# A change to a kernel

A Trainium2 kernel in raw Bass. Each change is traced through the code before it is run; then its result is given, and at the end why.

## The inputs

From the reference program:

~~~python
D_MODEL = 1024
BATCH = 1
SEQ = 512
DEPTH = 2
CHUNK = 64
N_EVEN = (DEPTH + 1) // 2
N_ODD = DEPTH // 2
EPS = 1e-6
POOL_WIDTH = D_MODEL // 2
POOL_WINDOWS = (2, 4, 8, 16)
POOL_N_GROUPS = len(POOL_WINDOWS)
POOL_GROUP = POOL_WIDTH // POOL_N_GROUPS
ATT_HEAD_DIM = 64
ATT_HEADS = (D_MODEL // 2) // ATT_HEAD_DIM
ATT_WIDTH = ATT_HEADS * ATT_HEAD_DIM
ATT_PREV_CHUNKS = 8
REL_CLIP = 256
MIX_IN = POOL_WIDTH + 3 * ATT_WIDTH
MIX_OUT = POOL_WIDTH + ATT_WIDTH
SSM_EXPAND = 2
SSM_D_INNER = SSM_EXPAND * D_MODEL
SSM_HEAD_DIM = 64
SSM_HEADS = SSM_D_INNER // SSM_HEAD_DIM
SSM_GROUPS = 8
SSM_HEADS_PER_GROUP = SSM_HEADS // SSM_GROUPS
SSM_D_STATE = 128
SSM_D_CONV = 4
SSM_CONV_DIM = SSM_D_INNER + 2 * SSM_GROUPS * SSM_D_STATE
SSM_IN = SSM_D_INNER + SSM_CONV_DIM + SSM_HEADS
DT_MIN = 0.001
DT_MAX = 0.1
MOE_GROUPS = 4
MOE_EXPERTS_PER_GROUP = 8
MOE_EXPERTS = MOE_GROUPS * MOE_EXPERTS_PER_GROUP
MOE_TOP_K = 2
MOE_D_FF = D_MODEL // 8
N_EVEN_2 = (DEPTH + 1) // 2
def setup_inputs(seed=0):
    out = dict(first_inputs(seed))
    for name, value in second_inputs(seed + 1).items():
        if name != "x":
            out[name + "_2"] = value
    return out
def setup_inputs(seed=0):
    import zlib
    import numpy as np
    out = dict(_drawn_inputs(seed))
    spreads = {}
    factors = {'pool_scale': 3.438,
     'rel_bias': 4.537,
     'ssm_conv_b': 5.634,
     'ssm_norm_w': 2.728,
     'moe_b_group': 6.864,
     'moe_b_expert': 6.677,
     'ev_q_norm_2': 8.0,
     'ev_k_norm_2': 8.0,
     'ev_v_norm_2': 3.865,
     'od_a_re_2': 64.0,
     'od_log_dt_2': 18.171,
     'od_b_re_2': 29.136,
     'od_b_im_2': 28.168,
     'od_c_re_2': 29.672,
     'od_c_im_2': 29.168,
     'ffn_conv_b_2': 3.437,
     'od_a_im_2': 6.325}
    for name, (base, spread) in spreads.items():
        noise = np.random.default_rng([zlib.crc32(name.encode()), seed]).standard_normal(out[name].shape)
        drawn = base * np.exp(spread * noise) if base else spread * noise
        out[name] = __import__('jax').numpy.asarray(drawn.astype(out[name].dtype))
    for name, factor in factors.items():
        out[name] = (out[name] * factor).astype(out[name].dtype)
    return out
~~~

## The kernel

This version passes the check below. Parts that the changes do not touch are left out, as marked.

~~~python
from contextlib import ExitStack
import concourse.bass as bass
from concourse import mybir
F32 = mybir.dt.float32
F32R = mybir.dt.float32r
I32 = mybir.dt.int32
ACT = mybir.ActivationFunctionType
ALU = mybir.AluOpType
AX = mybir.AxisListType
P = 128
SEQ = 512
D = 1024
KD = D // P
NT = SEQ // P
# ... lines 15 to 19 left out
HD = 64
REL_CLIP = 256
SSM_G = 8
SSM_H = 32
SSM_INNER = 2048
EXPERTS = 32
# ... lines 26 to 33 left out
S5_P = 64
S5_C = 16
S5_TILES = 32
S5_L = 4
S5_N = SEQ // S5_L
S5_LOW, S5_HIGH = 16, 8
# ... lines 40 to 50 left out
    def step(self, name, units=0, pairs=0, banks=0):
        self.u[name], self.p[name], self.b[name] = self.unit, self.pair, self.bank
        self.unit += units
        self.pair += pairs
        self.bank += banks
def make_plan():
    plan = Plan()
# ... lines 58 to 112 left out
class Engine:
    def __init__(self, eng, chain):
        self.e, self.chain = eng, chain
# ... lines 116 to 118 left out
    def wait(self, sem, events=1):
        entry = self._entry(sem)
        entry[0] += events
        self.e.wait_ge(sem, entry[1] + entry[0])
# ... lines 123 to 127 left out
    def link(self, ins):
        ins.then_inc(self.chain, 1)
        self.wait(self.chain)
    def loop(self, times, per):
        return Loop(self, times, per)
class Loop:
    def __init__(self, engine, times, per):
        self.engine, self.times, self.per = engine, times, per
# ... lines 136 to 139 left out
        for sem, n in self.per.items():
# ... lines 141 to 153 left out
def column_vectors(t):
    rows = [
# ... lines 156 to 175 left out
def bcast(ap, dim, n):
    shape = list(ap.shape)
    return ap.unsqueeze(dim).broadcast_to(shape[:dim] + [n] + shape[dim:])
def build(nc, t, out):
    plan = make_plan()
    ctx = ExitStack()
    def sem(name):
        return ctx.enter_context(nc.semaphore(name))
    def sb(name, shape, dt=F32, where=None):
        return (where or ctx).enter_context(nc.sbuf_tensor(name, shape, dt))
    X = sb("X", [P, KD, SEQ])
    HH = sb("HH", [P, KD, SEQ], F32R)
# ... lines 188 to 190 left out
    HF = sb("HF", [P, KD, SEQ])
# ... lines 192 to 194 left out
    rows, col_at, n_cols = column_vectors(t)
# ... lines 196 to 221 left out
    A_REV = sb("A_REV", [P, 2, S5_L, S5_TILES])
# ... lines 223 to 233 left out
    def region():
        return ExitStack()
# ... lines 236 to 261 left out
    r2 = region()
# ... lines 263 to 266 left out
    XG = sb("XG", [P, 2, D], F32, r)
    OG = sb("OG", [P, 2, D], F32, r)
    GH = sb("GH", [P, 2, KD, P], F32R, r)
    GL = sb("GL", [P, 2, KD, P], F32R, r)
# ... lines 271 to 303 left out
    r2 = region()
# ... lines 305 to 334 left out
    VR = sb("VR", [P, 16], F32, r)
# ... lines 336 to 341 left out
    r.close()
    r = region()
# ... lines 344 to 348 left out
    PGATE = sb("PGATE", [P, KD, SEQ], F32, r)
    r.close()
    r = region()
# ... lines 352 to 362 stand in the diff
    W3 = sb("W3", [P, 2, 4, P], F32, r)
    U4 = sb("U4", [P, 2, 4, S5_N], F32, r)
    FIRST = sb("FIRST", [P, S5_N], F32, r)
    Y4 = sb("Y4", [P, 4, S5_N], F32, r)
# ... lines 367 to 376 stand in the diff
    EARLY_GAP = sb("EARLY_GAP", [P, 40960 // 4], F32, r)
    r2 = region()
    BB_PR = sb("BB_PR", [P, 4, S5_TILES, S5_C], F32, r2)
    r2.close()
    r2 = region()
    ANGLE = sb("ANGLE", [P, 2, S5_TILES, S5_IDX], F32, r2)
    r2.close()
    V1_GAP = sb("V1_GAP", [P, 2048], F32, r)
    BRAW = sb("BRAW", [P, 2, S5_TILES, S5_C], F32, r)
    BB_NEW = sb("BB_NEW", [P, 2, S5_TILES, S5_C], F32, r)
# ... lines 387 to 402 left out
    shift_dram = nc.dram_tensor("shift_scratch", (2, D), F32, kind="Internal").ap()
    y_dram = nc.dram_tensor("y_scratch", (2 * SEQ, D), F32, kind="Internal").ap()
    w1x_dram = nc.dram_tensor("s5_w1x_scratch", (KD, P, 1024), F32, kind="Internal").ap()
    turn_dram = nc.dram_tensor("s5_turn_scratch", (KD, P, 1024), F32, kind="Internal").ap()
    bb_dram = nc.dram_tensor("s5_bb_scratch", (P, 2 * S5_TILES * S5_C), F32, kind="Internal").ap()
    tab_dram = nc.dram_tensor("s5_tab_scratch", (P, 2 * S5_TILES * S5_IDX), F32, kind="Internal").ap()
# ... lines 409 to 414 left out
    bank_ready = sem("bank_ready")
    bank_free = [sem(f"bank_free{i}") for i in range(4)]
    consts_ready = sem("consts_ready")
    dve_chain, act_chain, pool_chain = sem("dve_chain"), sem("act_chain"), sem("pool_chain")
# ... lines 419 to 424 left out
    sq_ready, sq_used, var_ready, root_ready = sem("sq_ready"), sem("sq_used"), sem("var_ready"), sem("root_ready")
    pre_ready, hi_ready, h_ready = sem("pre_ready"), sem("hi_ready"), sem("h_ready")
# ... lines 427 to 444 left out
    def unit_channels(pe, u, pair, xh, xl, tiles, first=True, last=True, off=0):
# ... lines 446 to 453 left out
    def first_unit(pe, u, pair, h, off=0):
        s = u % 2
        pe.e.wait_ge(split_ready, off + (u + 1))
        for k in range(KD):
            pe.e.wait_ge(h_ready, h + k + 1)
# ... lines 459 to 475 left out
        for tt in range(NT):
# ... lines 477 to 503 left out
        for name, first, n in (("ada", 0, 2), ("ada_mixin", 2, 4), ("ada_norm1", 9, 3)):
# ... lines 505 to 545 left out
    def load_unit(sp, first, second, off=0, u=None):
# ... lines 547 to 552 left out
        for src, dst in (first, second):
            sp.dma_start(dst(RAW[:, s, :]), src).then_inc(landed[s], 16)
    def block_unit(w, c0, rows=KD, row0=0):
        h = rows // 2
        view = w.rearrange("(k p) n -> p k n", p=P)
        part = lambda a, b: (view[:, row0 + a:row0 + b, bass.ds(c0, 256)] if not isinstance(c0, int)
                             else view[:, row0 + a:row0 + b, c0:c0 + 256],
                             lambda raw: raw[:, a * 256:b * 256].rearrange("p (k n) -> p k n", n=256))
        return part(0, h), part(h, rows)
    def paired_unit(w1, c1, w2, c2):
        def part(w, c, m):
            cols = slice(c, c + P) if isinstance(c, int) else bass.ds(c, P)
            return (w.rearrange("(k p) n -> p k n", p=P)[:, :, cols],
# ... lines 566 to 572 stand in the diff
        mix_in, mix_out = t["mix_w_in"][0], t["mix_w_out"][0]
        def ada(first, last):
            for n in range(first, last):
                slot, uses, before = ada_place(n)
                if before is not None:
                    sp.wait_ge(ada_used, before + 1)
                q, j = n // 4, n % 4
                src = t["ada_w"][q // 6].rearrange("(k p) n -> p k n", p=P)[:, 2 * j:2 * j + 2, (q % 6) * D:(q % 6) * D + D]
                sp.dma_start(ada_piece(slot), src).then_inc(ada_landed[slot], 16)
# ... lines 582 to 596 left out
        def ple(layer):
            wp, wg = t["ple_w_proj_2"][layer], t["ple_w_gate_2"][layer]
            plain(wg, 4)
            for half in range(2):
                view = wp.rearrange("(k p) n -> p k n", p=P)
                part = lambda k: (view[:, k, half * 512:half * 512 + 512], lambda raw: raw[:, k * 512:k * 512 + 512])
# ... lines 603 to 655 left out
        pool, link = engine.e, engine.link
# ... lines 657 to 681 left out
        for part in range(4):
# ... lines 683 to 685 left out
    def split_units(pool, first, last):
        last = min(last, plan.unit)
        if last - first >= 4:
            with pool.Fori(0, (last - first) // 2) as i:
                for b in range(2):
                    split_unit(pool, first + b, off=i * 2)
        else:
            for u in range(first, last):
                split_unit(pool, u)
# ... lines 695 to 719 left out
        for layer in range(2):
# ... lines 721 to 804 left out
    def act_norm_final(act):
# ... lines 806 to 823 left out
        act.e.activation(FINAL_VAR, FINAL_VAR, ACT.Sqrt).then_inc(root_ready, 1)
# ... lines 825 to 850 left out
    def dve_cut(dve, n, k):
        dve.wait(cut_hi)
        high = HH[:, k, :].bitcast(F32)
# ... lines 854 to 857 left out
        ins.then_inc(h_ready, 1)
# ... lines 859 to 861 left out
    def dve_norm_final(dve):
# ... lines 863 to 869 left out
        dve.e.scalar_tensor_tensor(RSTD[:], FINAL_VAR, EPS, RSTD[:], ALU.mult, ALU.add).then_inc(var_ready, 1)
        dve.wait(root_ready)
        dve.e.reciprocal(RSTD[:], RSTD[:]).then_inc(bank_free[b % 4], 1)
        dve.e.wait_ge(bank_free[b % 4], b // 4 + 1)
        for k in range(KD):
            if k >= 4:
                dve.wait(h_ready)
# ... lines 877 to 883 stand in the diff
    def act_root(act, tile, ready):
        act.wait(ready)
        act.e.activation(tile, tile, ACT.Sqrt).then_inc(root_ready, 1)
    def residual_pairs(n):
        last = plan.p[f"norm{n}"]
        if n in (1, 2, 3, 4):
            return [last - 4 + k // 2 for k in range(KD)]
        return [last - 1] * KD
# ... lines 892 to 911 left out
    def pool_norm(pool):
        for k in range(KD):
            pool.wait(norm_hi)
            pool.e.tensor_tensor(HL[:, k, :], norm_buffer(k), HH[:, k, :].bitcast(F32), ALU.subtract).then_inc(h_ready, 1)
    def dve_rstd(dve, total, tile, count):
        ins = dve.e.tensor_scalar(tile, total, 1.0 / count, EPS, ALU.mult, ALU.add)
        ins.then_inc(var_ready, 1)
        dve.wait(root_ready)
        dve.link(dve.e.reciprocal(tile, tile))
    def dve_root(dve, n):
        b = plan.b[f"norm{n}"]
        bank = full_bank(dve, b)
        dve.e.tensor_scalar(RSTD[:], bank[:], 1.0 / D, EPS, ALU.mult, ALU.add).then_inc(var_ready, 1)
        dve.wait(root_ready)
        dve.e.reciprocal(RSTD[:], RSTD[:]).then_inc(bank_free[b % 4], 1)
        dve.e.wait_ge(bank_free[b % 4], b // 4 + 1)
    def dve_norm(dve, n):
# ... lines 929 to 931 left out
        if n == PLAIN:
            for k in range(KD):
                ins = dve.e.scalar_tensor_tensor(HF[:, k, :], X[:, k, :], gain(k), RSTD[:], ALU.mult, ALU.mult)
            ins.then_inc(h_ready, 1)
            dve.passed(h_ready, 1)
            return
        def scale(k):
            if k >= 4:
                dve.wait(h_ready)
            if n in norm_shift:
                dve.e.tensor_tensor(norm_buffer(k), X[:, k, :], RSTD[:], ALU.mult).then_inc(dve.chain, 1)
# ... lines 943 to 945 left out
        for k in range(KD):
            if k + 1 < KD:
                scale(k + 1)
            if n in norm_shift:
                dve.wait(dve.chain)
# ... lines 951 to 953 left out
    def dve_residual(dve, name, n, units_per_pair, gate, first=0):
# ... lines 955 to 965 left out
    def pe_matrix(pe, name, n, first=0):
# ... lines 967 to 977 left out
    def act_copy_pairs(act, name, first, n, to, tokens, func=ACT.Copy):
# ... lines 979 to 1116 left out
    def dve_attention(dve, n, s, bias):
# ... lines 1118 to 1139 left out
        def rest(i):
            dve.wait(hi_ready)
# ... lines 1142 to 1147 left out
        scale(0)
        scale(1)
        for h in range(HEADS):
# ... lines 1151 to 1156 stand in the diff
                scale(h + 2)
            if n == 0 and h % 2 == 0 and h:
# ... lines 1159 to 1164 stand in the diff
        def exponential(h):
            act.wait(w["scaled"])
            for j in range(NT):
# ... lines 1168 to 1170 left out
        def high(i):
            act.wait(w["out"], 2)
            act.e.activation(HH[:, 4 + i, :], out_half(n, i), ACT.Copy).then_inc(hi_ready, 1)
# ... lines 1174 to 1188 left out
        for h in range(HEADS):
# ... lines 1190 to 1192 left out
            if h % 2 == 0 and h:
                high(h // 2 - 1)
        high(HEADS // 2 - 1)
    def pe_after_h(pe, pairs):
        for s in range(2):
            pe.e.wait_ge(evac[s], pairs // 2)
    moe_sems = {s: sem(f"moe_{s}") for s in ("exp_in", "exp_out", "consts", "mask", "experts", "mapped", "index", "saved", "rows_hi", "silu",
                                             "summed", "rows", "down", "combined", "shift",
# ... lines 1201 to 1207 stand in the diff
    IN_SLOT = GH[:, 1].rearrange("p k n -> p (k n)")[:, 0:2 * NT * SLOT_COLS].rearrange("p (r n) -> p r n", n=SLOT_COLS)
    slots_of = lambda c: (SLOTS + 1 - c) // 2
    def dve_cut_narrow(dve, wh, wl, w):
        dve.link(dve.e.tensor_copy(wh, w))
        dve.e.tensor_tensor(wl, w, wh.bitcast(F32), ALU.subtract).then_inc(narrow_ready, 1)
    def pe_logits(pe, b, wh, wl, n, fresh):
        pe.wait(narrow_ready)
        bank = take_bank(pe, b)
        for k in range(KD):
            if fresh:
                pe.wait(h_ready)
# ... lines 1219 to 1222 left out
        for tt in range(NT):
# ... lines 1224 to 1233 left out
        first = GATE[:, 11, :, 0]
        dve.link(dve.e.tensor_reduce(first, scratch, AX.X, ALU.max))
        dve.link(dve.e.tensor_tensor(mark, scratch, bcast(first, 2, n), ALU.is_equal))
    def dve_router(dve, layer):
# ... lines 1238 to 1242 left out
        dve.wait(root_ready)
# ... lines 1244 to 1280 left out
        place, rows = (bank[:, i * NT * EXPERTS:(i + 1) * NT * EXPERTS].rearrange("p (t e) -> p t e", e=EXPERTS) for i in range(2))
# ... lines 1282 to 1337 left out
    def act_shift_save(act, layer):
# ... lines 1339 to 1341 left out
        to = bass.AP(shift_dram.tensor, layer * D, [[1, P], [P, KD], [1, 1]])
# ... lines 1343 to 1367 left out
        for tt in range(NT):
# ... lines 1369 to 1372 left out
        for tt in range(NT):
# ... lines 1374 to 1433 left out
        for tt in range(NT):
# ... lines 1435 to 1441 left out
    def slot_loop(eng, first, step, per, lead=1):
# ... lines 1443 to 1453 left out
    def pe_moe(pe, layer):
        w, u0 = moe_sems, plan.u[f"moe{layer}"]
        rows_of = lambda s: XG[:, s % 2, :].rearrange("p (c k) -> p c k", k=KD)
        def rows(e, s):
# ... lines 1458 to 1485 left out
        def step(e, s):
            if stage(e, s, -1):
                rows(e, s + 1)
            if stage(e, s, 1):
                turn(e, s - 1)
            if stage(e, s):
                up(e, s)
            if stage(e, s, 1):
                down(e, s - 1)
# ... lines 1495 to 1501 left out
        for tt in range(NT):
            pe.wait(w["combined"])
# ... lines 1504 to 1510 left out
    def act_moe(act, layer):
        w, u0 = moe_sems, plan.u[f"moe{layer}"]
        def rows(e, s):
            act.wait(w["rows"])
# ... lines 1515 to 1526 left out
        def output(e, s):
# ... lines 1528 to 1531 left out
            act.e.activation(OG[:, s % 2, :].rearrange("p (b n) -> p b n", b=2), PAIR[p % 2][:], ACT.Copy).then_inc(evac[p % 2], 1)
        def first():
            rows(None, 0)
        def step(e, s):
            if stage(e, s, -1) and (s or e is not None):
                weights(e, s + 1)
            if stage(e, s, 2):
                output(e, s - 2)
            if stage(e, s, -1):
                rows(e, s + 1)
            if stage(e, s, 1):
                turned(e, s - 1)
            if stage(e, s):
                hidden(e, s)
        slot_loop(act, first, step, {w["rows"]: 2, w["down"]: 2}, lead=2)
        if layer:
            act_s5_exp(act)
# ... lines 1549 to 1560 stand in the diff
            act_s5_vectors(act)
    def dve_moe(dve, layer):
        w, u0 = moe_sems, plan.u[f"moe{layer}"]
        def rows(e, s):
            p = rows_pair(layer, s)
            dve.wait(w["rows_hi"])
            dve.e.tensor_tensor(GL[:, s % 2].rearrange("p (b k) n -> p b (k n)", b=2), PAIR[p % 2][:],
                                GH[:, s % 2].rearrange("p (b k) n -> p b (k n)", b=2).bitcast(F32), ALU.subtract).then_inc(evac[p % 2], 1)
# ... lines 1569 to 1580 left out
        def step(e, s):
            if stage(e, s, -1):
                if s or e is not None:
                    weights(e, s + 1)
                rows(e, s + 1)
            if stage(e, s):
                hidden(e, s)
        slot_loop(dve, first, step, {w["rows_hi"]: 2, w["silu"]: 2})
        if layer == 0:
            for q in range(9, 12):
                dve_ada_end(dve, q)
            dve_shift(dve, 1)
# ... lines 1593 to 1600 stand in the diff
        for i in range(4):
            p = rows_pair(layer, SLOTS) + i
            dve.wait(w["y_turned"])
# ... lines 1604 to 1615 left out
    def pool_moe(pool, layer):
# ... lines 1617 to 1628 left out
        def gather(s):
            if s >= 2:
                pool.e.wait_ge(w["rows"], SLOTS * layer + s - 1)
# ... lines 1632 to 1647 left out
    def sp_moe(engine, layer):
        w, sp, u0 = moe_sems, engine.e, plan.u[f"moe{layer}"]
# ... lines 1650 to 1655 left out
        def up(i, s):
            w1, w3 = weights_of(i, s, "moe_w1", "moe_w3")
            part = lambda m, wm: (wm.rearrange("(p k) n -> p (k n)", k=KD), lambda raw: raw[:, m * D:m * D + D])
# ... lines 1659 to 1678 left out
        for s in range(2 + 2 * passes, SLOTS):
            if s + 2 < SLOTS:
                if s + 2 == EXPERTS:
                    engine.wait(w["experts"])
# ... lines 1683 to 1690 stand in the diff
    SERIES = [1 / 13, 1 / 11, 1 / 9, 1 / 7, 1 / 5, 1 / 3]
    def at(expr, n, size=1):
        return slice(n, n + size) if isinstance(expr, int) else bass.ds(expr + n, size)
# ... lines 1694 to 1715 left out
        for tt in range(NT):
# ... lines 1717 to 1721 left out
        for tt in range(NT):
# ... lines 1723 to 1770 left out
    def act_ssm_conv(act, e, c, j):
        w, par = ssm_sems, c % 2
        first, tiles, step = conv_tiles(c, j)
# ... lines 1774 to 1787 left out
    def dve_ssm_conv(dve, e, c, j):
        w, par = ssm_sems, c % 2
        first, tiles, step = conv_tiles(c, j)
# ... lines 1791 to 1809 left out
        par = c % 2
# ... lines 1811 to 1888 left out
        w, par = ssm_sems, c % 2
# ... lines 1890 to 1967 left out
    def dve_ssm(dve):
# ... lines 1969 to 1972 left out
        def group(e, c):
            last = c == SSM_G - 1
# ... lines 1975 to 2005 left out
    def act_ssm_out(act, half):
        if half == 0:
            act.e.wait_ge(unit_done, plan.u["ssmout"])
        for k in range(KD):
# ... lines 2010 to 2016 left out
            act.e.activation(HH[:, k, :], G[:, half * KD + k, :], ACT.Copy).then_inc(hi_ready, 1)
# ... lines 2018 to 2030 left out
    def dve_ssm_out_low(dve, half):
        for k in range(KD):
            dve.wait(hi_ready)
            dve.e.tensor_tensor(HL[:, k, :], G[:, half * KD + k, :], HH[:, k, :].bitcast(F32), ALU.subtract)\
                 .then_inc(h_ready, 1)
# ... lines 2036 to 2056 left out
    gmlp_landed, half_ready, qk_ready, spatial_ready = (sem(s) for s in ("gmlp_landed", "half_ready", "qk_ready", "spatial_ready"))
# ... lines 2058 to 2090 left out
    def act_evin(act):
        act.e.dma_start(SPAT[:], t["ev_w_spatial_2"][0].rearrange("g t s -> t g s")).then_inc(gmlp_landed, 16)
        act.e.dma_start(SPAT_B[:], t["ev_b_spatial_2"][0].partition_broadcast(P)).then_inc(gmlp_landed, 16)
        act.e.dma_start(V_GAIN[:], t["ev_v_norm_2"][0].partition_broadcast(P)).then_inc(gmlp_landed, 16)
        for i, name in enumerate(("od_b_re_2", "od_b_im_2")):
            act.e.dma_start(BRAW[:, i], t[name][0].rearrange("(t h) p c -> (h p) t c", h=2)).then_inc(s5_sems["b_landed"], 16)
# ... lines 2097 to 2104 stand in the diff
        act_squares(act, 0)
        act_copy_pairs(act, "evin", 6, 1, K1, False)
        act_qk_root(act, 0)
# ... lines 2108 to 2114 left out
    def dve_evin(dve):
# ... lines 2116 to 2130 left out
        dve_s5_start(dve)
        b += 1
        dve.e.tensor_copy(FCUM[:, 0, :], full_bank(dve, b)[0:HEADS, :]).then_inc(bank_free[b % 4], 1)
# ... lines 2134 to 2141 stand in the diff
        b = plan.b["gmlp"]
        pe.wait(spatial_ready)
        for g in range(4):
# ... lines 2145 to 2151 left out
    def act_gmlp(act):
        for g in range(4):
            act.wait(pre_ready)
            act.e.activation(HH[:, g, :], VSQ[:, g, :], ACT.Copy).then_inc(hi_ready, 1)
    def dve_gmlp_norm(dve):
        evin_copied(dve, 2)
        groups = VA[:].rearrange("p n (g c) -> p (n g) c", c=P)
        dve.link(dve.e.tensor_tensor(VSQ[:], VA[:], VA[:], ALU.mult))
        dve.link(dve.e.tensor_reduce(VR[:], VSQ[:].rearrange("p n (g c) -> p (n g) c", c=P), AX.X, ALU.add))
        dve_rstd(dve, VR[:], VR[:], P)
        dve.link(dve.e.tensor_tensor(groups, groups, bcast(VR[:], 2, P), ALU.mult))
        dve.e.tensor_tensor(VA[:], VA[:], bcast(V_GAIN[:], 1, NT), ALU.mult).then_inc(spatial_ready, 1)
    def dve_gmlp(dve):
# ... lines 2165 to 2175 left out
        for g in range(4):
            dve.wait(hi_ready)
            dve.e.tensor_tensor(HL[:, g, :], VSQ[:, g, :], HH[:, g, :].bitcast(F32), ALU.subtract).then_inc(half_ready, 1)
# ... lines 2179 to 2181 left out
    def act_qk_root(act, i):
        last = plan.b["qknorm"] + 4 * i + 3
        act.e.wait_ge(bank_free[last % 4], last // 4 + 1)
        act.e.activation(VSQ[:], VSQ[:], ACT.Sqrt).then_inc(root_ready, 1)
    def dve_qknorm(dve, i):
# ... lines 2187 to 2194 left out
        dve.wait(root_ready)
# ... lines 2196 to 2218 left out
    def act_ffn(act, layer):
# ... lines 2220 to 2230 left out
        def high(e, u):
            act.wait(w["hidden"])
            settle(act)
            act.e.activation(FHH[:, at(times(e, 2), u), :], TMP[:, u % 2:u % 2 + 1, :], ACT.Copy).then_inc(w["hidden_hi"], 1)
# ... lines 2235 to 2250 left out
    def dve_ffn(dve, layer):
# ... lines 2252 to 2268 left out
        def low(e, u):
            dve.wait(w["hidden"])
            dve.wait(w["hidden_hi"])
            f = at(times(e, 2), u)
            dve.e.tensor_tensor(FHL[:, f, :], TMP[:, u % 2:u % 2 + 1, :], FHH[:, f, :].bitcast(F32), ALU.subtract)\
                 .then_inc(w["hidden_ready"], 1)
# ... lines 2275 to 2400 left out
    def dve_glu(dve):
# ... lines 2402 to 2410 left out
        dve_sum(dve, KD - 2, SQ)
        for k in range(KD - 1):
            dve_cut(dve, 9, k)
# ... lines 2414 to 2422 stand in the diff
    def sp_s5_reload(engine):
# ... lines 2424 to 2448 stand in the diff
    def act_s5_rows(act):
        for i, name in enumerate(("od_a_re_2", "od_a_im_2")):
            act.e.dma_start(AROW[:, i, :], t[name][0].rearrange("(t h) p -> t (h p)", h=2)).then_inc(s5_sems["a_landed"], 16)
        act.e.dma_start(LDT_ROW[:], t["od_log_dt_2"][0].partition_broadcast(P)).then_inc(s5_sems["a_landed"], 16)
    def pe_s5_vectors(pe):
        b = plan.b["s5a"]
        pe.e.wait_ge(s5_sems["a_landed"], 48)
        bank = take_bank(pe, b)
        for i in range(2):
            ins = nc.tensor.transpose(bank[:, i * S5_TILES:i * S5_TILES + S5_TILES], AROW[:, i, :], IDENT[0:S5_TILES, 0:S5_TILES])
# ... lines 2459 to 2462 left out
    def act_s5_exp(act):
        w = s5_sems
        act.wait(w["vec_in"])
        act.e.activation(vec["dt"], vec["ldt"], ACT.Exp).then_inc(w["vec_out"], 1)
    def act_s5_vectors(act):
        w = s5_sems
# ... lines 2469 to 2473 left out
    def dve_s5_angles(dve):
        w, v = s5_sems, vec
# ... lines 2476 to 2486 left out
        dve.e.tensor_copy(v["li"], bank[:, S5_TILES:2 * S5_TILES]).then_inc(bank_free[b % 4], 1)
        dve.e.wait_ge(s5_sems["a_landed"], 48)
# ... lines 2489 to 2505 left out
    def dve_s5_vectors(dve):
        w, v = s5_sems, vec
# ... lines 2508 to 2558 left out
    def dve_s5_powers(dve):
        w, v = s5_sems, vec
# ... lines 2561 to 2588 left out
    def act_s5_load(act):
        w = s5_sems
        for i, cn in enumerate(("od_c_re_2", "od_c_im_2")):
            for twice in range(2):
                act.e.dma_start(CRAW[:, i, :, twice, :], t[cn][0].rearrange("(k g) c p -> (g c) k p", g=8)).then_inc(w["landed"], 16)
# ... lines 2594 to 2597 left out
    def s5_a(k, i):
        return plan.b["s5"] + (4 + 6 * (k - 1) + i if k else i)
# ... lines 2600 to 2603 left out
    def s5_loop(eng, first, step, last, per):
        first()
        step(None, 0)
        with eng.loop((KD - 2) // 2, per) as e:
            for k in (1, 2):
                step(e, k)
        step(None, KD - 1)
        last()
    def t2(e, n):
        return 0 if e is None else e * n
    def pool_s5_index(pool):
        for n in range(S5_LOW):
            pool.e.memset(S5_AT[:, n:n + 1], float(n))
        for n in range(S5_HIGH):
            ins = pool.e.memset(S5_AT[:, S5_LOW + n:S5_LOW + n + 1], float(n * S5_LOW))
        ins.then_inc(s5_sems["index"], 1)
    def pool_s5_consts(pool):
        w = s5_sems
        for s in range(2):
# ... lines 2623 to 2637 stand in the diff
            ins = pool.e.tensor_tensor(PRP[:, i], a, b, ALU.mult)
        pool.link(ins)
        if k >= 2:
            pool.e.wait_ge(bank_ready, s5_y(k - 2) + 1)
        for part in range(2):
            for h in range(2):
                rows = slice(h * HD, h * HD + HD)
                ins = pool.e.tensor_tensor(CAX[rows, par, part, :, :, h, :], PRP[rows, 2 * part], PRP[rows, 2 * part + 1], ALU.subtract)
        ins.then_inc(w["ca"], 1)
        pool.wait(w["ca"])
        if k >= 2:
# ... lines 2649 to 2695 stand in the diff
                ins = nc.tensor.transpose(bank[:, i * P:i * P + P], W1X[:, par, part, i].rearrange("p j h c -> p (j h c)"), IDENT[:])
            ins.then_inc(bank_ready, 1)
        pe.wait(w["ca"])
        bank = take_bank(pe, s5_a(k, 2), t2(e, 3))
        for i in range(4):
            for part in range(2):
                ins = nc.tensor.matmul(bank[0:32, i * P:i * P + P], W1X[:, par, part, i, S5_L - 1].rearrange("p h c -> p (h c)"),
                                       CAX[:, par, part, i, 0:S5_L].rearrange("p j h c -> p (j h c)"), start=part == 0, stop=part == 1)
        ins.then_inc(bank_ready, 1)
        bank = take_bank(pe, s5_a(k, 3), t2(e, 3))
        for i in range(4):
            for j in range(S5_L):
                src = HF[:, step_at(e, k), :].rearrange("p k (n l) -> p (k n) l", l=S5_L)[:, :, j]
# ... lines 2709 to 2713 left out
        for part in range(2):
            for i in range(4):
                ins = nc.tensor.matmul(pair[:, part, i * P:i * P + P], W1_T[:, par, part, i, :], U4[:, par, i, :], start=True, stop=True)
        ins.then_inc(w["bu"], 1)
    def pe_s5_output(pe, e, k):
        w, par = s5_sems, k % 2
        pe.wait(w["state"])
# ... lines 2721 to 2735 left out
    def pe_s5_rows(pe):
        w = s5_sems
        b = plan.b["s5c"]
        pe.e.wait_ge(w["landed"], 64)
        for m in range(4):
            bank = take_bank(pe, b + m)
            for n in range(4):
                part, k = m // 2, 4 * (m % 2) + n
                ins = nc.tensor.transpose(bank[:, n * P:n * P + P], CRAW[:, part, k].rearrange("p d q -> p (d q)"), IDENT[:])
            ins.then_inc(bank_ready, 1)
    def pe_s5(pe):
        pe.wait(h_ready)
        def step(e, k):
            if e is not None or k < KD - 1:
                pe_s5_prepare(pe, e, k + 1)
            pe_s5_output(pe, e, k)
# ... lines 2752 to 2754 left out
    def act_s5_prepare(act, e, k):
        par = k % 2
        if k >= 2:
            act.e.wait_ge(bank_ready, t2(e, 12) + (s5_y(k - 2) + 1))
        for part in range(2):
            b = s5_a(k, part)
            bank = full_bank(act, b, t2(e, 3))
            act.e.activation(W1_T[:, par, part].rearrange("p t n -> p (t n)"), bank[:], ACT.Copy).then_inc(bank_free[b % 4], 1)
# ... lines 2763 to 2774 left out
    def act_s5_gelu(act, e, k):
        w, par, b = s5_sems, k % 2, s5_out(k)
# ... lines 2777 to 2780 left out
        act.e.activation(HH[:, step_at(e, k), :], SQ[:, par:par + 1, :], ACT.Copy).then_inc(hi_ready, 1)
    def act_s5_spill(act):
# ... lines 2783 to 2786 left out
        act.e.activation(TAB_NEW[:], TAB_NEW[:], ACT.Sin, scale=BELOW_TWO_PI).then_inc(w["tab"], 1)
        act.wait(w["tab"])
        act.e.dma_start(tab_dram, TAB_NEW[:].rearrange("p a t n -> p (a t n)")).then_inc(w["spilled"], 16)
    def act_s5_rows_end(act):
        w, b = s5_sems, plan.b["s5c"]
        for m in range(4):
            bank = full_bank(act, b + m)[:].rearrange("p (t h c) -> p t h c", h=2, c=S5_C)
            for h in range(2):
                rows = slice(h * HD, h * HD + HD)
                ins = act.e.activation(CK[rows, m // 2, 16 * (m % 2):16 * (m % 2) + 16, :], bank[rows, :, h, :], ACT.Copy)
            ins.then_inc(bank_free[(b + m) % 4], 1)
    def act_s5(act):
        w = s5_sems
        act.wait(w["consts"])
        def step(e, k):
            if e is not None or k < KD - 1:
                act_s5_prepare(act, e, k + 1)
            if e is not None or k:
                act_s5_gelu(act, e, k - 1)
            act_s5_output(act, e, k)
        s5_loop(act, lambda: act_s5_prepare(act, None, 0), step, lambda: act_s5_gelu(act, None, KD - 1), {w["gelu"]: 2})
    def dve_s5_start(dve):
        w = s5_sems
# ... lines 2810 to 2832 left out
    def dve_s5_states(dve, e, k):
        w, par, p = s5_sems, k % 2, plan.p["s5"] + k
        pair = PAIR[p % 2]
        dve.wait(w["bu"])
        dve.wait(turn_landed[par], 16)
        flat = lambda a: a.rearrange("p t n -> p (t n)")
        cos, sin, decay = flat(TURNING[:, par, 0]), flat(TURNING[:, par, 1]), flat(S5_DECAY[:, par])
        q = [flat(PR[:, i]) for i in range(4)]
        for i, (part, tab) in enumerate(((0, cos), (1, sin), (1, cos), (0, sin))):
            ins = dve.e.tensor_tensor(q[i], pair[:, part, :], tab, ALU.mult)
        ins.then_inc(evac[p % 2], 1)
        dve.e.wait_ge(evac[p % 2], t2(e, 1) + (p // 2 + 1))
        dve.e.tensor_tensor(q[0], q[0], q[1], ALU.add)
        dve.link(dve.e.tensor_tensor(q[2], q[2], q[3], ALU.subtract))
        dve.wait(w["decays"])
        for i in (0, 2):
            ins = dve.e.tensor_tensor_scan(q[i + 1], decay, q[i], 0.0, ALU.mult, ALU.add)
        dve.link(ins)
        if e is not None or k:
            dve.e.wait_ge(bank_ready, t2(e, 12) + (s5_y(k - 1) + 1))
        for part, (a, b, op) in enumerate(((cos, sin, ALU.subtract), (sin, cos, ALU.add))):
            dve.e.tensor_tensor(q[0], q[1], a, ALU.mult)
            dve.link(dve.e.tensor_tensor(q[2], q[3], b, ALU.mult))
            ins = dve.e.tensor_tensor(flat(XS[:, part]), q[0], q[2], op)
            if part == 0:
                dve.link(ins)
        ins.then_inc(w["state"], 1)
        dve.wait(w["state"])
    def dve_s5_skip(dve, e, k):
        par, b = k % 2, s5_out(k)
        d = COLS[:, col_at["od_d"] + k:col_at["od_d"] + k + 1] if e is None else COLS[:, bass.ds(e * 2 + (col_at["od_d"] + k), 1)]
        bank = full_bank(dve, b, t2(e, 3))
        dve.e.scalar_tensor_tensor(TMP[:, par:par + 1, :], HF[:, step_at(e, k), :], d, bank[:].rearrange("p (a n) -> p a n", a=1),
                                   ALU.mult, ALU.add).then_inc(bank_free[b % 4], 1)
    def dve_s5_rest(dve, e, k):
        par = k % 2
        dve.wait(hi_ready)
        dve.e.tensor_tensor(HL[:, step_at(e, k), :], SQ[:, par:par + 1, :], HH[:, step_at(e, k), :].bitcast(F32), ALU.subtract)\
             .then_inc(h_ready, 1)
        dve.passed(h_ready, 1)
# ... lines 2873 to 2889 stand in the diff
            cols = slice(half * 512, half * 512 + 512)
            for b in range(plan.b["store"] + 4 * half, plan.b["store"] + 4 * half + 4):
                sp.wait_ge(bank_free[b % 4], b // 4 + 1)
# ... lines 2893 to 2948 left out
    def pe_program(pe):
# ... lines 2950 to 2973 left out
        pe.wait(half_ready, 4)
# ... lines 2975 to 2983 left out
    def dve_program(dve):
# ... lines 2985 to 3007 left out
        dve.wait(s5_sems["spilled"], 32)
# ... lines 3009 to 3022 left out
    def pool_program(pool):
# ... lines 3024 to 3028 left out
        split_units(pool.e, 2, 4)
        split_units(pool.e, 4, 6)
        pool_strip(pool.e)
        split_units(pool.e, 6, plan.u["moe0"])
        pool_moe(pool, 0)
        split_units(pool.e, plan.u["norm2"], plan.u["norm2"] + 2)
        pool_norm(pool)
        split_units(pool.e, plan.u["norm2"] + 2, plan.u["moe1"])
        pool_moe(pool, 1)
# ... lines 3038 to 3046 stand in the diff
        for k in range(b - 4, b):
            pe.e.wait_ge(bank_free[k % 4], k // 4 + 1)
    sp_chain, pe_chain = sem("sp_chain"), sem("pe_chain")
# ... lines 3050 to 3083 left out
~~~

## The check

Each version is built for the chip and then run in the instruction-level simulator with its race detector on. The run must end, and the outputs must be finite and agree with the reference within bounds. A version can fail by a data race, a semaphore race, a deadlock, NaN or inf, wrong values, a read of memory that it has not written, or a refusal by the build. The simulator fills memory that was never written with NaN and refuses most reads of bytes that still belong to an earlier tile. The race detector takes semaphore waits and drains, with what follows from them, as order. Queue order serves between TensorE's matmuls and transposes, except in the row-tile case below; on another engine it does not order a compute instruction's write after an earlier compute instruction's read, whatever the distance. It also counts as data races, when nothing orders them, two engines on one PSUM bank and 32-partition quadrant, reads included; two matmuls from different row tiles of one tiling mode into one bank and quadrant; and two Pool instructions in which different Q7 cores both read or both write the same 16 partitions, the cores being counted from each operand's start partition. A wait on an engine's compute instruction covers its earlier compute instructions. Most reads of SBUF or PSUM bytes last written under another tensor's name are refused, padding included.

## Change 1, to the kernel above

~~~diff
--- before.py
+++ after.py
@@ -352,11 +352,15 @@
     XS = sb("XS", [P, 2, 4, S5_N], F32, r)
     PR = sb("PR", [P, 4, 4, S5_N], F32, r)
     CK = sb("CK", [P, 2, S5_TILES, S5_C], F32, r)
+    BB = sb("BB", [P, 2, S5_TILES, S5_C], F32, r)
     W1X = sb("W1X", [P, 2, 2, 4, S5_L, 2, S5_C], F32, r)
     TURNING = sb("TURNING", [P, 2, 2, 4, S5_N], F32, r)
     S5_DECAY = sb("S5_DECAY", [P, 2, 4, S5_N], F32, r)
-    CRAW = sb("CRAW", [P, 2, KD, 2, S5_P], F32, r)
     PRP = sb("PRP", [P, 4, 4, S5_L + 1, S5_C], F32, r)
+    W1_PR = sb("W1_PR", [P, 4, 4, S5_L, S5_C], F32, r)
+    r2 = region()
+    CRAW = sb("CRAW", [P, 2, KD, 2, S5_P], F32, r2)
+    r2.close()
     CAX = sb("CAX", [P, 2, 2, 4, S5_L + 1, 2, S5_C], F32, r)
     S5_GAP = sb("S5_GAP", [P, (12 * 1024 + 16 * 1024 + 34 * 1024 - 59 * 1024) // 4], F32, r)
     W1_T = sb("W1_T", [P, 2, 2, 4, P], F32, r)
@@ -367,10 +371,8 @@
     r.close()
     r = region()
     TAB = sb("TAB", [P, 2, S5_TILES, S5_IDX], F32, r)
-    BB = sb("BB", [P, 2, S5_TILES, S5_C], F32, r)
-    TABLE_PR = sb("TABLE_PR", [P, 2, 4, S5_N], F32, r)
-    W1X_NEW = sb("W1X_NEW", [P, 2, 2, 4, S5_L, 2, S5_C], F32, r)
-    TABLE_GAP = sb("TABLE_GAP", [P, (69632 - 22528) // 4], F32, r)
+    TURN_PR = sb("TURN_PR", [P, 2, 4, S5_N], F32, r)
+    TABLE_GAP = sb("TABLE_GAP", [P, (69632 - 10240) // 4], F32, r)
     TURN_NEW = sb("TURN_NEW", [P, 2, 2, 4, S5_N], F32, r)
     r.close()
     r = region()
@@ -566,7 +568,7 @@
                     lambda raw: raw.rearrange("p (k m n) -> p k m n", m=2, n=P)[:, :, m, :])
         return part(w1, c1, 0), part(w2, c2, 1)
     s5_sems = {s: sem(f"s5_{s}") for s in ("a_landed", "b_landed", "landed", "vec_in", "vec_out", "index", "consts", "bb", "angles",
-                                           "tab", "spilled", "reloaded", "w1x", "turning", "ca", "decays", "bu", "state",
+                                           "tab", "spilled", "reloaded", "tab_back", "w1x", "turning", "ca", "decays", "bu", "state",
                                            "gelu")}
     def sp_load_all(engine):
         sp = engine.e
@@ -877,7 +879,6 @@
             dve.e.scalar_tensor_tensor(norm_buffer(k), X[:, k, :], BOTH_GAIN[:, k:k + 1], RSTD[:], ALU.mult, ALU.mult).then_inc(norm_pre, 1)
         dve.passed(h_ready, 4)
     def dve_final_x(dve):
-        dve.wait(root_ready)
         dve.link(dve.e.reciprocal(FINAL_VAR, FINAL_VAR))
         for k in range(KD):
             dve.e.scalar_tensor_tensor(X[:, k, :], X[:, k, :], norm_gain[FINAL](k), FINAL_VAR, ALU.mult, ALU.mult)
@@ -1151,6 +1152,8 @@
             normalise(h)
             if n == 0:
                 ada_pieces(h)
+            elif h:
+                dve_s5_turning(dve, h - 1)
             if h % 2 and h > 1:
                 rest(h // 2 - 1)
             if h + 2 < HEADS:
@@ -1159,6 +1162,8 @@
                 b = att_bank(n, h, 3)
                 dve.e.wait_ge(bank_free[b % 4], b // 4 + 1)
                 dve_ada_end(dve, 5 + h // 2, att_full(dve, n, h, 3)[:, 2 * P:])
+        if n:
+            dve_s5_turning(dve, KD - 1)
         rest(HEADS // 2 - 1)
     def act_attention(act, n, s, pt):
         w = att_sems[n]
@@ -1201,7 +1206,8 @@
                                              "y_turned")}
     gathered = [sem("gathered0"), sem("gathered1")]
     scattered = [sem("scattered0"), sem("scattered1")]
-    y_landed = [sem("y_landed0"), sem("y_landed1")]
+    y_landed = [sem(f"y_landed{tt}") for tt in range(NT)]
+    Y_ROWS = [XG[:], OG[:]] + [a[:].rearrange("p r k n -> p r (k n)").bitcast(F32) for a in (GH, GL)]
     w2_landed = [sem("w2_landed0"), sem("w2_landed1")]
     narrow_ready = sem("narrow_ready")
     IN_PLACE = GH[:, 0]
@@ -1549,12 +1555,9 @@
         for c in range(2):
             act.e.wait_ge(scattered[c], 16 * slots_of(c) * (layer + 1))
         for tt in range(NT):
-            to = (XG, OG)[tt % 2]
-            if tt >= 2:
-                act.e.wait_ge(w["combined"], 4 * layer + tt - 1)
             for r in range(2):
                 row = r * SEQ + tt * P
-                act.e.dma_start(to[:, r, :], y_dram[row:row + P, :]).then_inc(y_landed[tt % 2], 16)
+                act.e.dma_start(Y_ROWS[tt][:, r, :], y_dram[row:row + P, :]).then_inc(y_landed[tt], 16)
         if layer == 0:
             act_shift_save(act, 1)
         else:
@@ -1593,8 +1596,8 @@
         else:
             dve_s5_angles(dve)
         for tt in range(NT):
-            src = (XG, OG)[tt % 2]
-            dve.wait(y_landed[tt % 2], 32)
+            src = Y_ROWS[tt]
+            dve.wait(y_landed[tt], 32)
             dve.link(dve.e.tensor_scalar(HTOK[:, tt, :], src[:, 0, :], SHARE[:, 0, tt:tt + 1], None, ALU.mult))
             dve.e.scalar_tensor_tensor(HTOK[:, tt, :], src[:, 1, :], SHARE[:, 1, tt:tt + 1], HTOK[:, tt, :], ALU.mult, ALU.add)\
                  .then_inc(w["combined"], 1)
@@ -1683,8 +1686,8 @@
                 up(0, s + 2)
             down(0, s)
         sp_unit[0] += SLOTS
-        for c in range(2):
-            engine.wait(y_landed[c], 2 * 32)
+        for tt in range(NT):
+            engine.wait(y_landed[tt], 32)
     ssm_sems = {s: sem(f"ssm_{s}") for s in ("exp_in", "exp_out", "log_ready", "cum_ready", "cum_saved", "conv_in", "conv_ready",
                                              "decay_in", "decay_out", "masked", "first_head", "gated")}
     row_landed = [sem("decay_row_landed0"), sem("decay_row_landed1")]
@@ -2097,8 +2100,8 @@
         act_copy_pairs(act, "evin", 0, 2, UA, False, ACT.Gelu_apprx_tanh)
         act_softplus(act, FGL[:, 0], gate_sems["exp_in"], gate_sems["exp_out"])
         act_copy_pairs(act, "evin", 2, 2, VA, True, ACT.Gelu_apprx_tanh)
+        act_root(act, VR[:], var_ready)
         act_s5_spill(act)
-        act_root(act, VR[:], var_ready)
         act_copy_pairs(act, "evin", 4, 2, Q1, False)
         act.e.wait_ge(unit_done, plan.u["evin"] + 1)
         evin_copied(act, 4)
@@ -2134,8 +2137,9 @@
         dve.e.wait_ge(bank_free[b % 4], b // 4 + 1)
         dve.e.tensor_tensor_scan(FCUM[:, 1, :], ONES[0:HEADS, 0:1].broadcast_to([HEADS, SEQ]), FCUM[:, 0, :], 0.0,
                                  ALU.mult, ALU.add).then_inc(w["cum_ready"], 1)
+        dve.wait(root_ready)
+        dve_gmlp_norm(dve)
         dve_final_x(dve)
-        dve_gmlp_norm(dve)
         for i in range(2):
             dve_qknorm(dve, i)
     def pe_gmlp(pe):
@@ -2414,9 +2418,8 @@
         tile(KD - 1)
         dve_cut(dve, 9, KD - 1)
         dve_sum(dve, KD - 1, SQ)
-    w1x_landed = [sem("s5_w1x_landed0"), sem("s5_w1x_landed1")]
     turn_landed = [sem("s5_turn_landed0"), sem("s5_turn_landed1")]
-    tables_saved = [sem("s5_tables_saved0"), sem("s5_tables_saved1")]
+    turn_saved = [sem("s5_turn_saved0"), sem("s5_turn_saved1")]
     CR, CI, STEP_HI, STEP_LO, MAG4 = range(5)
     BELOW_TWO_PI = 6.283185
     GRID = 16384.0
@@ -2424,25 +2427,21 @@
         w, sp = s5_sems, engine.e
         engine.wait(w["spilled"], 32)
         engine.wait(half_ready, 4)
-        sp.dma_start(TAB[:].rearrange("p a t n -> p (a t n)"), tab_dram).then_inc(w["reloaded"], 16)
-        sp.dma_start(BB[:].rearrange("p a t c -> p (a t c)"), bb_dram).then_inc(w["reloaded"], 16)
+        sp.dma_start(TAB[:].rearrange("p a t n -> p (a t n)"), tab_dram).then_inc(w["tab_back"], 16)
     def sp_s5_save(engine):
         w, sp = s5_sems, engine.e
         for k in range(KD):
             par = k % 2
-            engine.wait(w["w1x"])
-            sp.dma_start(w1x_dram[k], W1X_NEW[:, par].rearrange("p a t j h c -> p (a t j h c)")).then_inc(tables_saved[par], 16)
             engine.wait(w["turning"], 2)
-            sp.dma_start(turn_dram[k], TURN_NEW[:, par].rearrange("p a t n -> p (a t n)")).then_inc(tables_saved[par], 16)
+            sp.dma_start(turn_dram[k], TURN_NEW[:, par].rearrange("p a t n -> p (a t n)")).then_inc(turn_saved[par], 16)
         for par in range(2):
-            engine.wait(tables_saved[par], 16 * KD)
+            engine.wait(turn_saved[par], 8 * KD)
     def sp_s5_tables(engine, first, last):
         w, sp = s5_sems, engine.e
+        if first == 0:
+            sp.dma_start(BB[:].rearrange("p a t c -> p (a t c)"), bb_dram).then_inc(w["reloaded"], 16)
         for k in range(first, last):
             par = k % 2
-            if k >= 2:
-                sp.wait_ge(bank_ready, s5_a(k - 2, 2) + 1)
-            sp.dma_start(W1X[:, par].rearrange("p a t j h c -> p (a t j h c)"), w1x_dram[k]).then_inc(w1x_landed[par], 16)
             if k >= 2:
                 sp.wait_ge(w["state"], k - 1)
             sp.dma_start(TURNING[:, par].rearrange("p a t n -> p (a t n)"), turn_dram[k]).then_inc(turn_landed[par], 16)
@@ -2623,15 +2622,46 @@
             pool.e.wait_ge(evac[s], plan.p["s5"] // 2)
         pool.link(pool.e.memset(FIRST[:], 1.0))
         pool.e.memset(FIRST[:, 0:1], 0.0)
+        pool.e.memset(W1X[:], 0.0)
         pool.e.memset(CAX[:], 0.0)
         pool.e.memset(W3[:], 0.0).then_inc(w["consts"], 1)
         pool.wait(w["consts"])
         for b in range(plan.b["s5c"], plan.b["s5c"] + 4):
             pool.e.wait_ge(bank_free[b % 4], b // 4 + 1)
+        pool.wait(w["reloaded"], 16)
+    def dve_s5_turning(dve, k):
+        w, par, tiles = s5_sems, k % 2, slice(4 * k, 4 * k + 4)
+        if k == 0:
+            dve.wait(w["tab_back"], 16)
+        if k >= 2:
+            dve.e.wait_ge(turn_saved[par], 16 * (k // 2))
+        low = lambda i: bcast(TAB[:, i, tiles, 0:S5_LOW], 2, S5_HIGH)
+        high = lambda i: bcast(TAB[:, i, tiles, S5_LOW:], 3, S5_LOW)
+        table = lambda i: TURN_NEW[:, par, i].rearrange("p t (h l) -> p t h l", l=S5_LOW)
+        tmp = [TURN_PR[:, i].rearrange("p t (h l) -> p t h l", l=S5_LOW) for i in range(2)]
+        for i, (a, b, c, d, op) in enumerate(((1, 1, 0, 0, ALU.subtract), (0, 1, 1, 0, ALU.add))):
+            dve.e.tensor_tensor(tmp[0], high(a), low(b), ALU.mult)
+            dve.link(dve.e.tensor_tensor(tmp[1], high(c), low(d), ALU.mult))
+            dve.e.tensor_tensor(table(i), tmp[0], tmp[1], op).then_inc(w["turning"], 1)
+            dve.wait(w["turning"])
     def pool_tt(pool, o, a, b, op):
         pool.link(pool.e.tensor_tensor(o, a, b, op))
     def pool_s5_step(pool, k):
         w, par, tiles = s5_sems, k % 2, slice(4 * k, 4 * k + 4)
+        shape = lambda a: bcast(a, 2, S5_L)
+        br, bi = (shape(BB[:, i, tiles, :]) for i in range(2))
+        ar, ai = (bcast(A_REV[:, i, :, tiles].rearrange("p j t -> p t j"), 3, S5_C) for i in range(2))
+        for i, (a, b) in enumerate(((br, ar), (bi, ai), (br, ai), (bi, ar))):
+            ins = pool.e.tensor_tensor(W1_PR[:, i], a, b, ALU.mult)
+        pool.link(ins)
+        if k >= 2:
+            pool.e.wait_ge(bank_ready, s5_a(k - 2, 2) + 1)
+        for part, op in ((0, ALU.subtract), (1, ALU.add)):
+            for h in range(2):
+                rows = slice(h * HD, h * HD + HD)
+                ins = pool.e.tensor_tensor(W1X[rows, par, part, :, :, h, :], W1_PR[rows, 2 * part], W1_PR[rows, 2 * part + 1], op)
+        ins.then_inc(w["w1x"], 1)
+        pool.wait(w["w1x"])
         cr, ci = (bcast(CK[:, i, tiles, :], 2, S5_L + 1) for i in range(2))
         ar, ai, an = (bcast(a[:, :, tiles].rearrange("p j t -> p t j"), 3, S5_C) for a in (A_POW[:, 0], A_POW[:, 1], A_NEG))
         for i, (a, b) in enumerate(((cr, ar), (ci, ai), (cr, an), (ci, ar))):
@@ -2649,47 +2679,13 @@
             pool.e.wait_ge(w["state"], k - 1)
         pool.e.tensor_tensor(S5_DECAY[:, par], bcast(FIRST[:], 1, 4), bcast(S5K[:, MAG4, tiles], 2, S5_N), ALU.mult)\
             .then_inc(w["decays"], 1)
-    def pool_s5_table(pool, k):
-        w, par, tiles = s5_sems, k % 2, slice(4 * k, 4 * k + 4)
-        if k >= 2:
-            pool.e.wait_ge(tables_saved[par], 32 * (k // 2))
-        q = TABLE_PR[:].rearrange("p a t n -> p (a t n)").rearrange("p (q t j c) -> p q t j c", q=4, t=4, j=S5_L)
-        shape = lambda a: bcast(a, 2, S5_L)
-        br, bi = (shape(BB[:, i, tiles, :]) for i in range(2))
-        ar, ai = (bcast(A_REV[:, i, :, tiles].rearrange("p j t -> p t j"), 3, S5_C) for i in range(2))
-        for i, (a, b) in enumerate(((br, ar), (bi, ai), (br, ai), (bi, ar))):
-            pool_tt(pool, q[:, i], a, b, ALU.mult)
-        for part, op in ((0, ALU.subtract), (1, ALU.add)):
-            for h in range(2):
-                rows = slice(h * HD, h * HD + HD)
-                ins = pool.e.tensor_tensor(W1X_NEW[rows, par, part, :, :, h, :], q[rows, 2 * part], q[rows, 2 * part + 1], op)
-                if part + h < 2:
-                    pool.link(ins)
-        ins.then_inc(w["w1x"], 1)
-        pool.wait(w["w1x"])
-        low = lambda i: bcast(TAB[:, i, tiles, 0:S5_LOW], 2, S5_HIGH)
-        high = lambda i: bcast(TAB[:, i, tiles, S5_LOW:], 3, S5_LOW)
-        table = lambda i: TURN_NEW[:, par, i].rearrange("p t (h l) -> p t h l", l=S5_LOW)
-        tmp = [TABLE_PR[:, i].rearrange("p t (h l) -> p t h l", l=S5_LOW) for i in range(2)]
-        for i, (a, b, c, d, op) in enumerate(((1, 1, 0, 0, ALU.subtract), (0, 1, 1, 0, ALU.add))):
-            pool_tt(pool, tmp[0], high(a), low(b), ALU.mult)
-            pool_tt(pool, tmp[1], high(c), low(d), ALU.mult)
-            pool.e.tensor_tensor(table(i), tmp[0], tmp[1], op).then_inc(w["turning"], 1)
-            pool.wait(w["turning"])
-    def pool_s5_tables(pool):
-        w = s5_sems
-        pool.e.wait_ge(half_ready, 4)
-        pool.link(pool.e.memset(W1X_NEW[:], 0.0))
-        pool.wait(w["reloaded"], 32)
-        for k in range(KD):
-            pool_s5_table(pool, k)
     def pool_s5(pool):
         pool_s5_consts(pool)
         for k in range(KD):
             pool_s5_step(pool, k)
     def pe_s5_prepare(pe, e, k):
         w, par = s5_sems, k % 2
-        pe.wait(w1x_landed[par], 16)
+        pe.wait(w["w1x"])
         for part in range(2):
             bank = take_bank(pe, s5_a(k, part), t2(e, 3))
             for i in range(4):
@@ -2873,17 +2869,20 @@
     def dve_s5(dve):
         w = s5_sems
         def step(e, k):
+            if e is not None or k > 1:
+                dve_s5_rest(dve, e, k - 2)
+            dve_s5_states(dve, e, k)
             if e is not None or k:
                 dve_s5_skip(dve, e, k - 1)
-            dve_s5_states(dve, e, k)
-            if e is not None or k:
-                dve_s5_rest(dve, e, k - 1)
-        def last():
-            dve_s5_skip(dve, None, KD - 1)
-            dve_s5_rest(dve, None, KD - 1)
-        s5_loop(dve, lambda: None, step, last,
-                {w["bu"]: 2, turn_landed[0]: 16, turn_landed[1]: 16, w["decays"]: 2, w["state"]: 2, hi_ready: 2, h_ready: 2,
-                 dve.chain: 10})
+        step(None, 0)
+        step(None, 1)
+        with dve.loop((KD - 2) // 2, {w["bu"]: 2, turn_landed[0]: 16, turn_landed[1]: 16, w["decays"]: 2, w["state"]: 2,
+                                      hi_ready: 2, h_ready: 2, dve.chain: 10}) as e:
+            for k in (2, 3):
+                step(e, k)
+        dve_s5_rest(dve, None, KD - 2)
+        dve_s5_skip(dve, None, KD - 1)
+        dve_s5_rest(dve, None, KD - 1)
     out_saved = sem("out_saved")
     def sp_store(sp):
         for half in range(2):
@@ -3038,9 +3037,7 @@
         split_units(pool.e, plan.u["norm5"], plan.u["norm5"] + 2)
         pool_s5_index(pool)
         pool_norm(pool)
-        split_units(pool.e, plan.u["norm5"] + 2, plan.u["evout"] + 2)
-        pool_s5_tables(pool)
-        split_units(pool.e, plan.u["evout"] + 2, plan.u["glu"])
+        split_units(pool.e, plan.u["norm5"] + 2, plan.u["glu"])
         pool_s5(pool)
         split_units(pool.e, plan.u["glu"], plan.unit)
     def pe_banks_read(pe, b):
~~~

### Trace

1. Hunks in order.
   - SBUF layout: BB moves into the S5 region. W1_PR is added, CRAW goes into a sub-region `r2` that is closed before CAX, and S5_GAP is unchanged.
   - Table region: BB, TABLE_PR and W1X_NEW are dropped, TURN_PR is added, and TABLE_GAP is resized.
   - Semaphores: `tab_back` added.
   - `dve_final_x` loses its `root_ready` wait.
   - `dve_attention` (n=1) gains `dve_s5_turning` calls.
   - MoE: `y_landed` becomes four semaphores, and Y_ROWS uses XG, OG, GH, GL.
   - `act_moe`, `dve_moe` and `sp_moe` follow that change.
   - `act_evin`: `act_root` precedes the spill.
   - `dve_evin`: gmlp norm precedes final x.
   - Save, reload and table functions change. W1X is now built on Pool in `pool_s5_step`.
   - `pe_s5_prepare` waits `w1x`, `dve_s5` is re-pipelined, and `pool_program` loses `pool_s5_tables`.

2. Layout sizes per partition. BB is 2*32*16*4 = 4096 bytes. W1X is 2*2*4*4*2*16*4 = 8192. PRP is 4*4*5*16*4 = 5120. W1_PR is 4*4*4*16*4 = 4096. CRAW is 2*8*2*64*4 = 8192. CAX is 2*2*4*5*2*16*4 = 10240.
   - CRAW formerly took 8192 of its own. Now BB 4096 plus W1_PR 4096 replaces those 8192, and CRAW overlays the first 8192 bytes of CAX.
   - Total is unchanged, so everything after CAX keeps its address. CAX stays at the same offset: before it, old was W1X+TURNING+DECAY+CRAW+PRP, new is BB+W1X+TURNING+DECAY+PRP+W1_PR, equal.
   - W1X, TURNING and S5_DECAY shift up by 4096; PRP shifts down by 4096.

3. Does CRAW/CAX sharing order correctly? CRAW is read by `pe_s5_rows` transposes, and `act_s5_rows_end` evacuates them with `bank_free`. `pool_s5_consts` issues `pool.e.memset(CAX[:], 0.0)` before the loop `for b in range(plan.b["s5c"], plan.b["s5c"] + 4): pool.e.wait_ge(bank_free[b % 4], b // 4 + 1)`.
   - The memset of CAX therefore precedes the wait on the banks that prove CRAW was read. Before it the printed waits are `pool.e.wait_ge(evac[s], plan.p["s5"] // 2)`, over pairs before s5.
   - Does an evac at pair `plan.p["s5"]` cover the s5c transposes? evac is incremented by whichever engine empties the pair. The last pairs before s5 are those of ple0. PE order decides whether the s5c transposes precede the last of ple0's matmuls: if PE runs `pe_s5_rows` before those, then an evac of the last ple0 pairs implies an earlier PE transpose is done, since TensorE completes in order.
   - `pe_program` prints only `pe.wait(half_ready, 4)`; the position of `pe_s5_rows` is left out.

4. When is CRAW loaded, and what precedes it? `act_s5_load` DMAs CRAW with `landed`, 4 DMAs, 64. Its position is left out. In the old code CRAW sat at a different address than now: old offset from W1X start was 8192+8192+4096 = 20480 after W1X's start, which was at the present BB start.
   - New CRAW begins at CAX's start: BB 4096 + W1X 8192 + TURNING 2*2*4*128*4 = 16384 + S5_DECAY 2*4*128*4 = 4096 + PRP 5120 + W1_PR 4096 = 37888 past BB's start. Correcting the figure just used: TURNING is 16384, so old CRAW began at 8192+16384+4096 = 28672 and ended at 36864, PRP ended at 41984, CAX began there.
   - Recomputing the new: 4096+8192+16384+4096+5120+4096 = 41984. CAX agrees at 41984, and CRAW spans 41984 to 50176, where it was 28672 to 36864.

5. Which tensors of other regions lie beneath the new CRAW span, live at its load? S5_GAP's formula, 12+16+34-59 = 3 KiB, and the unprinted region lines hide it. EARLY_GAP is 40960 bytes, then BB_PR of 4*32*16*4 = 8192, then ANGLE of 2*32*24*4 = 6144, then V1_GAP 8192 after the gap, then BRAW, BB_NEW.
   - The early region starts at the same `r` base as the table region and perhaps as the S5 region. BB_PR and ANGLE occupy 40960 to 49152 of that region, and V1_GAP the space from 40960 to 49152.
   - XS 2*4*128*4 = 4096, PR 4*4*128*4 = 8192, CK 4096 precede BB; the absolute overlap is not formed here. This remains possible, not certain.

6. Is BB read under its own name and late enough? `sp_s5_tables` with `first == 0` issues `sp.dma_start(BB..., bb_dram).then_inc(w["reloaded"], 16)`, and Pool waits `pool.wait(w["reloaded"], 16)`. The bb_dram write is covered on SP by `engine.wait(w["spilled"], 32)` in `sp_s5_reload`, earlier on SP. The destination bytes were old W1X bytes, which the same function formerly loaded by DMA at `first == 0` with no printed wait for k=0. BB's new span [0,4096) is the first half of old W1X's, so the caller's guard covers it as before.
   - TURNING for k=0,1 is also DMA'd without a wait for k<2. Its new span is 12288 to 28672; the old was 8192 to 24576. The new 24576 to 28672 lay under old S5_DECAY, written later by Pool after `evac`. Whether the region's earlier tenant had left there by the SP time is not printed.

7. W1X memset: `pool.e.memset(W1X[:], 0.0)` precedes `.then_inc(w["consts"], 1)` and `pool.wait(w["consts"])`, which covers earlier Pool instructions. W1X for step k writes only diagonal rows; zeros persist in the other half since `rows` with `h` index the same blocks each time. Guard for k>=2: `bank_ready >= s5_a(k - 2, 2) + 1`, the bank of the matmul that last reads W1X of that parity. Good. The W1_PR rewrite at k+1 follows `pool.wait(w["w1x"])`, which covers the reads.
   - PE waits `w["w1x"]` then `w["ca"]`; lines 2752 to 2754 are left out. If they keyed `w1x_landed`, they would name a removed variable. Lines 2752-2754 are unchanged by the diff, so they cannot contain the removed `w1x_landed` names in the passing result.8. Turning tables. `dve_s5_turning(k)` for k=0 waits `tab_back` 16. For k=2 it waits `turn_saved[0] >= 16`, for k=3 `turn_saved[1] >= 16`, for k=7 `turn_saved[1] >= 48`, one DMA per k and parity. The final SP wait `8 * KD` = 64 is four DMAs of 16. TURN_PR is 4096 and TAB is 6144, so TURN_NEW starts at 10240 plus 59392 = 69632, as before (22528 + 47104).
   - TURN_PR reuse: part 1 rewrites `tmp[0]` after `dve.wait(w["turning"])`, which orders the earlier reads. Closed.
   - Calls: h=1..7 give k=0..6, then `KD - 1` after the loop gives 7. HEADS is 8, so all eight appear once.

9. Could SP and DVE block each other? SP saves k after `turning`, and DVE at k=2 needs the save of k=0. SP reaches `sp_s5_save` at an unprinted place; it formerly followed Pool work after unit evout+1's split, and units up to there need no attention result. No cycle is shown.

10. Roots. DVE waits `root_ready` once before `dve_gmlp_norm`, which waits again through `dve_rstd`. ACT runs the final sqrt, then `act_root(VR)`. Counts match, and the moved wait still precedes the FINAL_VAR reciprocal.

11. MoE rows. Each of four semaphores gets 32 per layer, and both DVE and SP wait 32. The loads follow the `scattered` waits, which sit after all slots, so GH and GL have been consumed by the matmuls. GL and GH keep their names through the bitcast.

12. DVE S5 pipeline: at k=1 states and skip(0). At loop trip 0, k=2: rest(0), states(2), skip(1). Last trip, e=2, k=3, true 7: rest(5), states(7), skip(6). The tail is rest(6), skip(7), rest(7). skip(k-1) overwrites TMP last read by gelu(k-3), whose `hi_ready` was waited in rest(k-3). PE's bu(k) needs no skip(k-1). Closed.

13. Weighing. Table order, W1X guards, counts and pipeline close. The weak place is the CRAW overlay: `pool.e.memset(CAX[:], 0.0)` stands ahead of the `bank_free` waits for `s5c`, the only printed waits that prove CRAW's transposes ended. Only an unseen order of `pe_s5_rows` against the earlier pairs or units could close it, and the new CRAW bytes also have an unseen earlier tenant. The forecast is a data race on those bytes, held with moderate doubt.

Verdict before the run: it fails with a data race (chance of passing: 46 in 100).

### Result

The version passed the check.

## Why change 1 passed

A near version failed with a data race:

~~~text
RaceCondition: Single-core race (core 0)
READ(VR) without proper synchronization with prior op WRITE(VR) which is DVE instruction #1338, but this READ is only synchronized with DVE instructions through #1337.
Prior Instruction I-14040 : DVE TensorScalarPtr wait:S[dve_chain]>=410 out=[dt.float32@VR_set:[[16, 128], [1, 16]]] in=[dt.float32@VR_set:[[16, 128], [1, 16]], 0.0078125, 0.000001] op0=AluOpType.mult reverse0=False op1=AluOpType.add reverse1=False apply_transpose=False is_tensor_scalar_addr=False is_scalar_tensor_tensor=False is_tensor_tensor_scan=False negate_second_output=False  update:S[var_ready]++1
[cut]
~~~

From that version to this one:

~~~diff
--- before.py
+++ after.py
@@ -880,5 +880,4 @@
         dve.passed(h_ready, 4)
     def dve_final_x(dve):
-        dve.wait(root_ready)
         dve.link(dve.e.reciprocal(FINAL_VAR, FINAL_VAR))
         for k in range(KD):
@@ -2139,4 +2138,5 @@
         dve.e.tensor_tensor_scan(FCUM[:, 1, :], ONES[0:HEADS, 0:1].broadcast_to([HEADS, SEQ]), FCUM[:, 0, :], 0.0,
                                  ALU.mult, ALU.add).then_inc(w["cum_ready"], 1)
+        dve.wait(root_ready)
         dve_gmlp_norm(dve)
         dve_final_x(dve)
~~~

The likeliest break was the swap that puts `dve_gmlp_norm(dve)` before `dve_final_x(dve)`. ACT raises `root_ready` for two square roots: FINAL_VAR's in `act_norm_final`, then VR's in `act_root(act, VR[:], var_ready)`. A wait only counts events, so DVE must use up the first before the wait inside `dve_rstd`. The added `dve.wait(root_ready)` ahead of `dve_gmlp_norm(dve)` does that. The next wait then means VR's root, which ACT takes after waiting on `var_ready`; that orders the reciprocal after both the DVE write and ACT's root.

The near version kept the wait in `dve_final_x`. There `dve_rstd`'s wait could be met by FINAL_VAR's root. The prior instruction is I-14040, the `tensor_scalar` with 0.0078125 and 0.000001 that raises `var_ready`, DVE #1338; the message cuts off the reader. The two versions differ only in where DVE waits, and ACT's root of VR waits on `var_ready` in both, so the reader is the following reciprocal of VR, covered only through #1337.

The deciding rule comes from the message: the read needs synchronization that reaches the write. The Trainium skill's VectorE page likewise says the DRAIN does not make a same-engine read-after-write safe. The near version's effect on a chip was not run.

The trace in hindsight. Step 13 went wrong. It called the `bank_free` waits "the only printed waits" that could prove CRAW was read. Step 3 had already quoted `pool.e.wait_ge(evac[s], plan.p["s5"] // 2)`, ahead of the CAX memset, and shown how it could cover the transposes. A conditional doubt was then forecast as a fault. The run reports no race on those bytes.

Step 10 closed rightly and named the order on both engines, but it rested on matching counts and did not say which root each wait must mean; `dve_rstd` beside `dve_final_x` showed the risk.

Steps 4 and 6 also miscounted TURNING: 2\*2\*4\*128\*4 is 8192, not 16384. From BB's start, CAX begins at 33792 and CRAW spans 33792 to 41984; old CRAW spanned 20480 to 28672, so step 4's first figure was right. TURNING moves from 8192–16384 to 12288–20480, so its bytes that lay under old S5_DECAY are 16384 to 20480, not step 6's 24576 to 28672. The old and new CAX starts still agree.

Step 7 argued from "the passing result" before any result was known.

To carry over. When two consumers of one counting semaphore change order, match each wait to the event it must mean, and see that the earlier event is waited for first. Equal totals of increments and waits do not show this.
